# A change to a kernel

A Trainium2 kernel in Tile. Each change is traced through the code before it is run; then its result is given, and at the end why.

## The inputs

From the reference program:

~~~python
D_MODEL = 1024
BATCH = 1
SEQ = 1024
DEPTH = 1
HEAD_DIM = 64
ATTN_HEADS = 8
ATTN_W = ATTN_HEADS * HEAD_DIM
CONV_W = 256
MEM_HEADS = 4
MEM_W = MEM_HEADS * HEAD_DIM
MIX_W = ATTN_W + CONV_W + MEM_W
N_MEM = 256
DILATED_PATTERNS = ((128, 1), (512, 4), (2048, 16))
ROPE_THETA = 500000.0
ROT_DIM = HEAD_DIM // 4
CONV_K = 31
FFN_CONV_K = 3
D_FF = 2816
IN_COLS = 3 * ATTN_W + 2 * CONV_W + MEM_W
SPLITS = (ATTN_W, 2 * ATTN_W, 3 * ATTN_W, 3 * ATTN_W + 2 * CONV_W)
NORM_EPS = 1e-6
NEG_INF = -1e30
kernel_name = "hybrid_dilated_conformer_memory_block"
_drawn_inputs = setup_inputs
def setup_inputs(seed: int = 0) -> dict:
    key = jax.random.key(seed)
    ks = jax.random.split(key, 24)
    f32 = jnp.float32
    def nrm(k, shape, scale):
        return jax.random.normal(k, shape, f32) * scale
    def gain(k, shape):
        return 1.0 + 0.02 * jax.random.normal(k, shape, f32)
    offsets = jax.random.randint(ks[2], (BATCH, 1), 0, 1024, dtype=jnp.int32)
    positions = (jnp.arange(SEQ, dtype=jnp.int32)[None, :] + offsets).astype(jnp.int32)
    return {
        "x": nrm(ks[0], (BATCH, SEQ, D_MODEL), 1.0),
        "mem": nrm(ks[1], (BATCH, N_MEM, D_MODEL), 1.0),
        "positions": positions,
        "mix_norm_g": gain(ks[3], (DEPTH, D_MODEL)),
        "mem_norm_g": gain(ks[4], (DEPTH, D_MODEL)),
        "w_in": nrm(ks[5], (DEPTH, D_MODEL, IN_COLS), D_MODEL ** -0.5),
        "w_mem_kv": nrm(ks[6], (DEPTH, D_MODEL, 2 * MEM_W), D_MODEL ** -0.5),
        "q_norm_g": gain(ks[7], (DEPTH, HEAD_DIM)),
        "k_norm_g": gain(ks[8], (DEPTH, HEAD_DIM)),
        "mq_norm_g": gain(ks[9], (DEPTH, HEAD_DIM)),
        "mk_norm_g": gain(ks[10], (DEPTH, HEAD_DIM)),
        "conv_dw_w": nrm(ks[11], (DEPTH, CONV_K, CONV_W), CONV_K ** -0.5),
        "conv_dw_b": nrm(ks[12], (DEPTH, CONV_W), 0.02),
        "conv_ln_g": gain(ks[13], (DEPTH, CONV_W)),
        "conv_ln_b": nrm(ks[14], (DEPTH, CONV_W), 0.02),
        "w_out": nrm(ks[15], (DEPTH, MIX_W, D_MODEL), MIX_W ** -0.5),
        "ffn_norm_g": gain(ks[16], (DEPTH, D_MODEL)),
        "w_up": nrm(ks[17], (DEPTH, D_MODEL, 2 * D_FF), D_MODEL ** -0.5),
        "ffn_dw_w": nrm(ks[18], (DEPTH, FFN_CONV_K, 2 * D_FF), FFN_CONV_K ** -0.5),
        "ffn_dw_b": nrm(ks[19], (DEPTH, 2 * D_FF), 0.02),
        "w_down": nrm(ks[20], (DEPTH, D_FF, D_MODEL), D_FF ** -0.5),
    }
def setup_inputs(seed=0):
    import zlib
    import numpy as np
    out = dict(_drawn_inputs(seed))
    spreads = {}
    factors = {'mix_norm_g': 7.666,
     'mem_norm_g': 8.0,
     'q_norm_g': 8.0,
     'k_norm_g': 8.0,
     'mq_norm_g': 8.0,
     'mk_norm_g': 8.0,
     'conv_dw_b': 33.774,
     'conv_ln_g': 39.736,
     'conv_ln_b': 43.016,
     'ffn_norm_g': 14.155,
     'ffn_dw_b': 14.051}
    for name, (base, spread) in spreads.items():
        noise = np.random.default_rng([zlib.crc32(name.encode()), seed]).standard_normal(out[name].shape)
        drawn = base * np.exp(spread * noise) if base else spread * noise
        out[name] = __import__('jax').numpy.asarray(drawn.astype(out[name].dtype))
    for name, factor in factors.items():
        out[name] = (out[name] * factor).astype(out[name].dtype)
    return out
~~~

## The kernel

This version passes the check below. Parts that the changes do not touch are left out, as marked.

~~~python
from fractions import Fraction
import numpy as np
import concourse.bass as bass
import concourse.tile as tile
from concourse import mybir
F = mybir.dt.float32
R = mybir.dt.float32r
I32 = mybir.dt.int32
AF = mybir.ActivationFunctionType
OP = mybir.AluOpType
AX = mybir.AxisListType.X
PSUM = bass.MemoryType.PSUM
DRAM = bass.MemoryType.DRAM
S, D = 1024, 1024
NT = S // 128
KT = D // 128
FF = 2816
NF = FF // 128
EPS = 1e-6
MAGIC = 12582912.0
BIG, RAW, SC, TAPS = 16, 4, 2, (0, 3)
ROUNDS = [[4, 5, 0], [1, 6, 7], [2, 3]]
def constants():
# ... lines 24 to 37 left out
    parts = []
# ... lines 39 to 44 left out
    row = np.tile(np.r_[inv, np.array(parts, np.float32)], (128, 1))
    c["small"] = np.concatenate([np.eye(128, dtype=np.float32), row], axis=1)
    return c
class Steps:
    def __init__(self):
        self.kinds, self.left, self.freed, self.work = {}, {}, [], []
    def kind(self, name, pool, count, tag=None, bufs=None):
        self.kinds[name] = pool, tag or name, bufs or count
        self.left[name] = count
    def new(self, name, shape, dtype=F):
        while not self.left[name]:
            yield
        self.left[name] -= 1
        pool, tag, bufs = self.kinds[name]
        return pool.tile(shape, dtype, name=name, tag=tag, bufs=bufs)
    def several(self, n, name, shape, dtype=F):
        tiles = []
        for _ in range(n):
            tiles.append((yield from self.new(name, shape, dtype)))
        return tiles
    def free(self, *names):
        self.freed += names
    def start(self, *work):
        self.work += work
    def tick(self):
        for name in self.freed:
            self.left[name] += 1
        self.freed = []
        done = [w for w in self.work[:] if next(w, self) is self]
        self.work = [w for w in self.work if w not in done]
def block(tc, a, out):
    nc = tc.nc
    pe, act, dve, pool, sp = nc.tensor, nc.scalar, nc.vector, nc.gpsimd, nc.sync
    def f32(ap):
        return ap.bitcast(F)
    def passes(n):
        return [(k, i, j) for k in n for i, j in ((0, 0), (0, 1), (1, 0))]
    def natural(t):
        return t.rearrange("p (q s r) -> p q r s", r=4, s=16)
    def classed(t):
        return t.rearrange("p (q r s) -> p q r s", r=4, s=16)
    cpool = tc.alloc_tile_pool(name="consts", bufs=1)
    dpool = tc.alloc_tile_pool(name="scratch", bufs=1, space=DRAM)
    small = cpool.tile([128, 141], F, name="small")
    ident, inv, tau = small[:, 0:128], small[:, 128:136], small[:, 136:141]
    sp.dma_start(small, a["c_small"])
    identr = cpool.tile([128, 128], R, name="identr")
    dve.tensor_copy(identr, ident)
    expo = cpool.tile([128, 4], F, name="expo")
    pool.memset(expo, -0.5)
    def rsqrt(dst, src, scale):
        pool.tensor_scalar(dst, src, scale, EPS, OP.mult, OP.add)
        pool.tensor_tensor(dst, dst, expo[:, : dst.shape[1]], OP.pow)
    qk_d = [dpool.tile([128, 4, S], F, name=f"qk_d{p}") for p in range(4)]
    v_d = [dpool.tile([S, 4, 128], F, name=f"v_d{c}") for c in range(2)]
    vr_d = [dpool.tile([4, 256, 4, 128], F, name=f"vr_d{c}") for c in range(2)]
    qm_d = dpool.tile([128, 4, S], F, name="qm_d")
    km_d = dpool.tile([128, 4, 256], F, name="km_d")
    vm_d = dpool.tile([256, 4, 128], F, name="vm_d")
    m_d = dpool.tile([128, 8, 2, S], F, name="m_d")
    stored = {}
    def count(key):
        stored[key] = stored.get(key, 0) + 1
    st = Steps()
    psp = tc.alloc_tile_pool(name="psum", bufs=1, space=PSUM)
    for name, n in (("proj", 2), ("turn", 2), ("s", 2), ("o", 1), ("z", 1)):
        st.kind(name, psp, n)
    at = tc.alloc_tile_pool(name="attention", bufs=1, side="right")
    for name, n in (("early", BIG), ("qk", 4), ("prob", 5), ("v", 2), ("pt", 2), ("u", 1), ("mx_part", 2)):
        st.kind(name, at, n, "big", BIG)
    for name, n in (("pairs", 1), ("qe", 1), ("stat", 2), ("z1", 1), ("z2", 1), ("w", 1), ("wd", 1), ("w2", 1),
                    ("rows", 1), ("wc", 1)):
        st.kind(name, at, n)
    masks = at.tile([128, 4, 256], F, name="masks")
    zero = at.tile([128, 1], F, name="zero")
    pool.memset(zero, 0.0)
    mixed, kind_of = {}, {4: "mx_a", 5: "mx_a", 0: "mx_a", 1: "mx_b", 2: "mx_b", 3: "mx_a", 6: "mx_a", 7: "mx_a"}
    def new_mixed(k):
        store = not st.left.get(kind_of[k])
        parts = yield from st.several(2, "mx_part" if store else kind_of[k], [128, S], R)
        return parts, store
    def finish_mixed(k, parts, store):
        if store:
            for i, t in enumerate(parts):
                sp.dma_start(m_d[:, k, i], f32(t))
            st.free("mx_part", "mx_part")
        else:
            mixed[k] = parts
        count(("mixed", k))
    def scores(t, ps, mask, nm, den):
        dve.tensor_tensor_reduce(t, ps, mask, -0.125, 3.0e38, OP.add, OP.min, nm)
        act.activation(t, t, AF.Exp, bias=nm, scale=-1.0, accum_out=den)
    def scores_of(n, blocks):
        probs, waiting = [], []
        for u in range(0, n + 2, 2):
            for x in waiting:
                scores(*x)
            if waiting:
                st.free("s")
                waiting = []
            if u < n:
                if u % 4 == 0:
                    prob = yield from st.new("prob", [128, 4, 256])
                ps = yield from st.new("s", [128, 2, 256])
                for i in range(2):
                    q, ks, mask, nm, den = blocks(u + i)
                    for j in range(2):
                        pe.matmul(ps[:, i], q, ks[j], start=(j == 0), stop=(j == 1))
                    waiting.append((prob[:, u % 4 + i], ps[:, i], mask, nm, den))
                    probs.append(prob[:, u % 4 + i])
                yield
        return probs
    def turned(blocks):
        hl = None
        for g in range(0, 12, 4):
            if g:
                if hl is None:
                    hl = yield from st.several(2, "pt", [128, 8, 128], R)
                hi, lo = (t[:, g - 4 : g] for t in hl)
                act.activation(hi, ps, AF.Copy)
                dve.tensor_tensor(lo, ps, f32(hi), OP.subtract)
                st.free("turn")
            if g < 8:
                ps = yield from st.new("turn", [128, 4, 128])
# ... lines 169 to 172 left out
    def gather(ps, terms):
        n = len(terms)
        for i, (c0, c1, val, pr) in enumerate(terms):
            pe.matmul(ps[:, c0:c1], val, pr, start=(i == 0), stop=(i == n - 1))
    def split_mixed(k, parts, src, cut=slice(None)):
        hi, lo = (t[:, cut] for t in parts)
        act.activation(natural(hi), classed(src), AF.Copy)
        yield
        dve.tensor_tensor(natural(lo), classed(src), f32(natural(hi)), OP.subtract)
    def softmax_weights(stat, probs, order, ready):
        z1 = yield from st.new("z1", [16, 2, 8, 8])
# ... lines 184 to 190 left out
        for g in range(2):
            for b in range(8):
                pe.matmul(ps[0:16, 128 * g + 16 * b : 128 * g + 16 * b + 16], ident[:, 16 * b : 16 * b + 16],
                          stat[:, g], start=True, stop=True)
        yield
        l1 = ps[0:16, 0:128].rearrange("p (b t j) -> p t j b", t=2, j=8)
# ... lines 197 to 235 left out
        yield
        for n, u in enumerate(order):
            pool.tensor_scalar(probs[u], probs[u], wc[:, u : u + 1], 0.0, OP.mult, OP.add)
            if n % SC == SC - 1:
# ... lines 240 to 242 left out
    def head(h):
        p, o = h // 2, h % 2
        while stored.get(("qk", p), 0) < NT:
            yield
        q, k, ks, qc = yield from st.several(4, "qk", [128, S], R)
        sp.dma_start(f32(q), qk_d[p][:, o])
        sp.dma_start(f32(k), qk_d[p][:, 2 + o])
# ... lines 250 to 261 left out
        def blocks(n):
# ... lines 263 to 270 left out
            else:
                if u == 0:
                    st.free("qk", "qe")
                c, r = u // 4, u % 4
                q_ap = qc[:, r, 128 * c : 128 * c + 128]
# ... lines 276 to 278 left out
        probs = yield from scores_of(16, blocks)
        st.free("qk", "qk", "qk")
        if h < 7:
            st.start(head(h + 1))
        ready = [0]
        order = [*range(8), 8, 9, 12, 13, 10, 11, 14, 15]
        st.start(softmax_weights(stat, probs, order, ready))
        while stored.get(("v", h // 4), 0) < NT:
            yield
        vn, vc = yield from st.several(2, "v", [128, NT, 128], R)
        sp.dma_start(f32(vn), v_d[h // 4][:, h % 4].rearrange("(b p) d -> p b d", p=128))
        sp.dma_start(f32(vc), vr_d[h // 4][:, :, h % 4].rearrange("r (c p) d -> p (r c) d", p=128))
# ... lines 291 to 307 left out
        for j in range(4):
# ... lines 309 to 319 left out
            if j != 2:
                st.free(*["prob"] * (1 if j < 2 else 2))
            terms = []
            if j < 2:
# ... lines 324 to 333 left out
            gather(ps, terms)
            st.free("pt", "pt")
            if j == 1 or j == 3:
                st.free("v")
# ... lines 338 to 343 left out
        to, frm = (64, 0) if h % 2 else (0, 64)
# ... lines 345 to 355 left out
    def memory_heads(p):
# ... lines 357 to 369 left out
        parts, store = yield from new_mixed(6 + p)
        for half in range(2):
            pairs = yield from st.new("pairs_m", [128, 512])
            for o in range(2):
                stat = yield from st.new("stat_m", [128, 3, 4])
                def blocks(u):
                    c0 = 512 * half + 128 * u
                    return (qs[o][:, c0 : c0 + 128], [kms[o][:, i] for i in range(2)], zero.to_broadcast([128, 256]),
                            stat[:, 0, u : u + 1], stat[:, 1, u : u + 1])
                prob = yield from scores_of(4, blocks)
                yield
                dve.reciprocal(stat[:, 2], stat[:, 1])
                yield
                for u in range(4):
                    pool.tensor_scalar(prob[u], prob[u], stat[:, 2, u : u + 1], 0.0, OP.mult, OP.add)
                yield
                st.free("stat_m")
                hl = yield from turned([prob[u][:, 128 * k : 128 * k + 128] for k in range(2) for u in range(4)])
                st.free("prob")
                ps = yield from st.new("o", [128, 512])
                gather(ps, [(0, 512, vms[o][:, k], part[:, 4 * k : 4 * k + 4]) for k in range(2) for part in hl])
                st.free("pt", "pt")
                yield
                to, frm = (64, 0) if o else (0, 64)
                dst = pairs[to : to + 64]
                act.activation(dst, ps[frm : frm + 64], AF.Copy)
                yield
                dve.tensor_tensor(dst, ps[to : to + 64], dst, OP.add)
                st.free("o")
            yield
            yield from split_mixed(6 + p, parts, pairs, slice(512 * half, 512 * half + 512))
            st.free("pairs_m")
        st.free("q_m", "km", "vm", "q_m", "km", "vm")
        yield
        finish_mixed(6 + p, parts, store)
        if p == 0:
            st.start(memory_heads(1))
    pw = tc.alloc_tile_pool(name="projections", bufs=1)
    for name, n in (("w_raw", 2), ("w_hi", 8), ("w_lo", 8)):
        st.kind(name, pw, n)
    with tc.tile_pool(name="p1", bufs=1, side="right") as p1:
        for name, n in (("raw", RAW), ("sq", 1), ("s4", 2), ("r4", 2),
                        ("t1", 1), ("t2", 1), ("hl", 2), ("out", 3), ("conv", 3), ("st6", 2), ("mv", 2), ("rv", 2)):
            st.kind(name, p1, n)
        hnT = [[pw.tile([128, 4, KT, 128], R, name=f"hnT{h}{i}") for i in range(2)] for h in range(2)]
        def by_row(src, name):
            t = yield from st.new("early", [128, D])
            sp.dma_start(t, bass.AP(tensor=src.tensor, offset=0, ap=[[0, 128], [1, D]]))
            return t
        class Chunk:
            def __init__(self, src, c0, n=1, step=256):
                self.src, self.c0, self.n, self.step, self.parts = src, c0, n, step, {}
        def load_chunks(chunks):
            for c in chunks:
                w = 256 // c.n
                for k2 in range(KT // 2):
                    raw = yield from st.new("w_raw", [128, 2, 256])
                    for k in range(2):
                        rows = c.src[256 * k2 + 128 * k : 256 * k2 + 128 * k + 128]
                        sp.dma_start(raw[:, k].rearrange("p (n w) -> p n w", n=c.n),
                                     bass.AP(tensor=rows.tensor, offset=rows.offset + c.c0,
                                             ap=[[rows.shape[1], 128], [c.step, c.n], [1, w]]))
                    st.start(split_chunk(c, k2, raw))
                    yield
        def split_chunk(c, k2, raw):
            yield
            yield
            hi = yield from st.new("w_hi", [128, 2, 256], R)
            lo = yield from st.new("w_lo", [128, 2, 256], R)
            act.activation(hi, raw, AF.Copy)
            yield
            pool.tensor_tensor(lo, raw, f32(hi), OP.subtract)
            st.free("w_raw")
            for k in range(2):
                c.parts[2 * k2 + k] = hi[:, k], lo[:, k]
        ss = p1.tile([128, 16], F, name="ss")
        rs = p1.tile([128, 16], F, name="rs")
        def norm_rows(src, g, col, parts, by_class):
            xn = yield from st.new("early", [128, D])
            act.activation(xn, src, AF.Square, accum_out=ss[:, col : col + 1])
            yield
            rsqrt(rs[:, col : col + 1], ss[:, col : col + 1], 1.0 / D)
            yield
            dve.scalar_tensor_tensor(xn, src, rs[:, col : col + 1], g, OP.mult, OP.mult)
            st.free("early")
            yield
            for half in range(2):
                ps = yield from st.new("s", [128, 4, 128])
                for k in range(4):
                    c0 = 128 * (4 * half + k)
                    pe.transpose(ps[:, k], xn[:, c0 : c0 + 128], ident)
                if half:
                    st.free("early")
                st.start(evacuate_rows(ps, col, *(t[:, 4 * half : 4 * half + 4] for t in parts), by_class))
                yield
        def evacuate_rows(ps, col, hi, lo, by_class):
            if by_class:
                ps = ps.rearrange("p k (e s r) -> p (k e) r s", r=4, s=16)
                hi, lo = (t.rearrange("p k (e r s) -> p (k e) r s", r=4, s=16) for t in (hi, lo))
            act.activation(hi, ps, AF.Copy)
            dve.tensor_tensor(lo, ps, f32(hi), OP.subtract)
            st.free("s")
            count(("norm", col))
            yield
        memT = [[], []]
        xs = []
        def load_x():
            for b in range(NT):
                t = yield from st.new("early", [128, D])
                sp.dma_start(t, a["x"][0, 128 * b : 128 * b + 128, :])
                xs.append(t)
                yield
        def norms():
            g = yield from by_row(a["mix_norm_g"], "g_mix")
            for b in range(NT):
                while len(xs) <= b:
                    yield
                yield from norm_rows(xs[b], g, b, [t[:, b % 4] for t in hnT[b // 4]], True)
            st.free("early")
            ms = []
            for t in range(2):
                m = yield from st.new("early", [128, D])
                sp.dma_start(m, a["mem"][0, 128 * t : 128 * t + 128, :])
                ms.append(m)
                for i in range(2):
                    memT[t].append((yield from st.new("early", [128, KT, 128], R)))
            g = yield from by_row(a["mem_norm_g"], "g_mem")
            yield
            yield
            for t in range(2):
                yield from norm_rows(ms[t], g, 8 + t, memT[t], False)
            st.free("early")
        rot_c = p1.tile([128, 8, 16], F, name="rot_c")
        rot_s = p1.tile([128, 8, 16], F, name="rot_s")
        def rotary():
            room = yield from st.new("early", [128, 1024])
            posr, posf = room[0:8, 0:128].bitcast(I32), room[0:8, 128:256]
            posT, ang, ang_h, ang_l = room[:, 256:264], room[:, 264:328], room[:, 328:392], room[:, 392:456]
            tot, sc = (room[:, c : c + 128].rearrange("p (i n) -> p i n", i=2) for c in (456, 584))
            touch = room[:, 712:713]
            sp.dma_start(posr, a["positions"].rearrange("o (b p) -> (o b) p", p=128))
            act.activation(touch, expo[:, 0:1], AF.Sin)
            dve.tensor_copy(posf.rearrange("p (e r s) -> p e r s", e=2, r=4),
                            posr.rearrange("p (e s r) -> p e r s", e=2, r=4))
            ps = yield from st.new("z", [128, 512])
            pe.transpose(ps[:, :8], posf, ident[:8, :8])
            dve.tensor_copy(posT, ps[:, :8])
            st.free("z")
            dve.tensor_tensor(ang.rearrange("p (b f) -> p b f", f=8),
                              posT[:, :, None].to_broadcast([128, 8, 8]),
                              inv[:, None, :].to_broadcast([128, 8, 8]), OP.mult)
            dve.tensor_scalar(ang_l, ang, 4097.0, 0.0, OP.mult, OP.add)
            dve.tensor_tensor(ang_h, ang_l, ang, OP.subtract)
            dve.tensor_tensor(ang_h, ang_l, ang_h, OP.subtract)
            dve.tensor_tensor(ang_l, ang, ang_h, OP.subtract)
            turn = yield from st.new("early", [128, 10, 64])
            whole = yield from st.new("early", [128, 10, 64])
            for i, part in enumerate((ang_h, ang_l)):
                dve.tensor_tensor(turn[:, 5 * i : 5 * i + 5],
                                  part[:, None, :].to_broadcast([128, 5, 64]),
                                  tau[:, :, None].to_broadcast([128, 5, 64]), OP.mult)
            yield
            def fraction(t, w):
                for _ in range(2):
                    dve.tensor_scalar(w, t, MAGIC, MAGIC, OP.add, OP.subtract)
                    dve.tensor_tensor(t, t, w, OP.subtract)
                    yield
            yield from fraction(turn, whole)
            dve.tensor_tensor(turn[:, 0:5], turn[:, 0:5], turn[:, 5:10], OP.add)
            dve.tensor_tensor(turn[:, 1:3], turn[:, 1:3], turn[:, 3:5], OP.add)
            dve.tensor_tensor(turn[:, 1], turn[:, 1], turn[:, 2], OP.add)
            dve.tensor_tensor(tot[:, 0], turn[:, 0], turn[:, 1], OP.add)
            dve.tensor_scalar(tot[:, 1], tot[:, 0], 1.0, 0.25, OP.mult, OP.add)
            yield from fraction(tot, whole[:, 0:2])
            dve.tensor_scalar(tot, tot, -0.5, 0.5, OP.max, OP.min)
            yield
            act.activation(sc, tot, AF.Sin, scale=6.2831845)
            yield
            sin, cos = (sc[:, i].rearrange("p (b f) -> p b f", f=8) for i in range(2))
            pool.tensor_scalar(rot_c[:, :, 0:8], cos, 1.0, 0.0, OP.mult, OP.add)
            pool.tensor_scalar(rot_c[:, :, 8:16], cos, 1.0, 0.0, OP.mult, OP.add)
            pool.tensor_scalar(rot_s[:, :, 0:8], sin, 1.0, 0.0, OP.mult, OP.add)
            pool.tensor_scalar(rot_s[:, :, 8:16], sin, -1.0, 0.0, OP.mult, OP.add)
            st.free("early", "early", "early")
            count("rotary")
        gains = p1.tile([128, 4, 64], F, name="gains")
        cwT = p1.tile([128, 2, 34], F, name="cwT")
        def small_constants():
            for i, g in enumerate(("q_norm_g", "k_norm_g", "mq_norm_g", "mk_norm_g")):
                sp.dma_start(gains[:, i], bass.AP(tensor=a[g].tensor, offset=0, ap=[[0, 128], [1, 64]]))
            cw = yield from st.new("early", [34, 256])
            sp.dma_start(cw[0:31], a["conv_dw_w"][0])
            sp.dma_start(cw[31:32], a["conv_dw_b"])
            sp.dma_start(cw[32:33], a["conv_ln_g"])
            sp.dma_start(cw[33:34], a["conv_ln_b"])
            yield
            yield
            yield
            ps = yield from st.new("z", [128, 2, 256])
            for i in range(2):
                pe.transpose(ps[:, i, :34], cw[:, 128 * i : 128 * i + 128], ident[:34, :34])
            yield
            dve.tensor_copy(cwT, ps[:, :, :34])
            st.free("z", "early")
            for i, m in enumerate(("m1", "m1e", "m2a", "m2b")):
                sp.dma_start(masks[:, i], a["c_" + m])
        def heads(ps, g, rot, dst, key):
            raw = yield from st.new("raw", [128, 4, 64])
            sq = yield from st.new("sq", [128, 4, 64])
            act.activation(raw.rearrange("p h d -> p (h d)"), ps[:, :256], AF.Copy)
            act.activation(sq, raw, AF.Square)
            st.free("proj")
            yield
            s4 = yield from st.new("s4", [128, 4])
            r4 = yield from st.new("r4", [128, 4])
            dve.tensor_reduce(s4, sq, AX, OP.add)
            st.free("sq")
            yield
            rsqrt(r4, s4, 1.0 / 64)
            st.free("s4")
            yield
            for h in range(4):
                dve.scalar_tensor_tensor(raw[:, h], raw[:, h], r4[:, h : h + 1], gains[:, g[h]], OP.mult, OP.mult)
            st.free("r4")
            yield
            if rot is not None:
                while not stored.get("rotary"):
                    yield
                t1 = yield from st.new("t1", [128, 4, 16])
                t2 = yield from st.new("t2", [128, 4, 16])
                c16, s16 = (t[:, rot : rot + 1, :].to_broadcast([128, 4, 16]) for t in (rot_c, rot_s))
                pool.tensor_tensor(t1, raw[:, :, 0:16], c16, OP.mult)
                pool.tensor_tensor(t2, raw[:, :, 0:16], s16, OP.mult)
                pool.tensor_tensor(raw[:, :, 0:8], t1[:, :, 0:8], t2[:, :, 8:16], OP.add)
                pool.tensor_tensor(raw[:, :, 8:16], t1[:, :, 8:16], t2[:, :, 0:8], OP.add)
                st.free("t1", "t2")
            yield
            hl = yield from st.new("hl", [128, 4, 128], R)
            act.activation(hl[:, :, 0:64], raw, AF.Copy)
            yield
            dve.tensor_tensor(hl[:, :, 64:128], raw, f32(hl[:, :, 0:64]), OP.subtract)
            st.free("raw")
            yield
            pt = yield from st.new("turn", [128, 4, 128], R)
            for h in range(4):
                pe.transpose(pt[:, h], hl[:, h], identr)
            st.free("hl")
            yield
            t = yield from st.new("out", [128, 4, 128], R)
            act.activation(t, f32(pt), AF.Copy)
            st.free("turn", "out")
            sp.dma_start(dst, f32(t))
            count(key)
        def values(ps, dst, by_class, key):
            v = yield from st.new("out", [128, 4, 128], R)
            src = ps[:, :256].rearrange("p (h d) -> p h d", d=64)
            act.activation(v[:, :, 0:64], src, AF.Copy)
            yield
            dve.tensor_tensor(v[:, :, 64:128], src, f32(v[:, :, 0:64]), OP.subtract)
            st.free("proj", "out")
            sp.dma_start(dst, f32(v))
            for e, rows in enumerate(by_class):
                sp.dma_start(rows, f32(v[64 * e : 64 * e + 64]))
            count(key)
        def done_qk(p):
            return lambda t, ps: heads(ps, (0, 0, 1, 1), t, qk_d[p][:, :, 128 * t : 128 * t + 128], ("qk", p))
        def done_v(c):
            return lambda t, ps: values(ps, v_d[c][128 * t : 128 * t + 128],
                                        [vr_d[c][:, 32 * t + 16 * e : 32 * t + 16 * e + 16] for e in range(2)], ("v", c))
        def done_qm(t, ps):
            return heads(ps, (2,) * 4, None, qm_d[:, :, 128 * t : 128 * t + 128], "qm")
        def done_km(t, ps):
            return heads(ps, (3,) * 4, None, km_d[:, :, 128 * t : 128 * t + 128], "km")
        def done_vm(t, ps):
            return values(ps, vm_d[128 * t : 128 * t + 128], [], "vm")
# ... lines 645 to 659 left out
        def rows_times(c, done):
            for t in range(NT):
                yield from tile_times([x[:, t % 4] for x in hnT[t // 4]], t, t, c, done, t == NT - 1)
        PAD = 15
        conv_in, conv = {}, {}
        def gated_units(i, c):
# ... lines 666 to 668 left out
            for half in range(2):
                pss = []
                for part in (1, 0):
                    ps = yield from st.new("proj", [128, 512])
                    pss.append(ps)
                    for k, u, v in passes(range(KT)):
                        while k not in c.parts:
                            yield
                        pe.matmul(ps, c.parts[k][u][:, 128 * part : 128 * part + 128],
                                  hnT[half][v][:, :, k],
                                  start=(k == 0 and u == 0 and v == 0), stop=(k == KT - 1 and u == 1))
                        if k % 2 and u == 1 and half and part == 0:
# ... lines 681 to 688 left out
        def gate(ps, sg):
            act.activation(sg, ps, AF.Sigmoid)
            st.free("proj")
            yield
        def gated(i, half, pss, sg):
            dst = conv_in[i][:, PAD + 512 * half : PAD + 512 * half + 512]
            dve.tensor_tensor(natural(dst), classed(pss[1]), classed(sg), OP.mult)
            st.free("proj", "out")
            if half:
                st.start(conv_taps(i))
            yield
        def conv_taps(i):
# ... lines 701 to 703 left out
            for k in range(31):
                src, w = conv_in[i][:, k : k + S], cwT[:, i, k : k + 1]
                if k == 0:
                    dve.tensor_scalar(acc, src, w, cwT[:, i, 31:32], OP.mult, OP.add)
                else:
                    dve.scalar_tensor_tensor(acc, src, w, acc, OP.mult, OP.add)
                for _ in range(1 + (k % 3 < TAPS[i])):
                    yield
            st.free("conv")
            count("conv")
            if i:
                st.start(conv_norm(0, "z"), conv_norm(1, "turn"))
        def conv_norm(first, kind):
            for b in range(first, NT, 2):
                cut = slice(128 * b, 128 * b + 128)
                ps = yield from st.new(kind, [128, 256])
                for i in range(2):
                    pe.transpose(ps[:, 128 * i : 128 * i + 128], conv[i][:, cut], ident)
                yield
                st6 = yield from st.new("st6", [128, 6])
                mv = yield from st.new("mv", [128, 2])
                rv = yield from st.new("rv", [128, 1])
                xh = yield from st.new("raw", [128, 256])
                dve.bn_stats(st6, ps)
                dve.bn_aggr(mv, st6)
                rsqrt(rv, mv[:, 1:2], 1.0)
                yield
                dve.tensor_scalar(xh, ps, mv[:, 0:1], rv, OP.subtract, OP.mult)
                st.free("st6", "mv", "rv")
                yield
                for i in range(2):
                    pe.transpose(ps[:, 128 * i : 128 * i + 128], xh[:, 128 * i : 128 * i + 128], ident)
                st.free("raw")
                yield
                for i in range(2):
                    act.activation(conv[i][:, cut], ps[:, 128 * i : 128 * i + 128], AF.Identity,
                                   scale=cwT[:, i, 32:33], bias=cwT[:, i, 33:34])
                st.free(kind)
                count("conv_norm")
            if first == 0:
                while stored["conv_norm"] < NT:
                    yield
                for i in range(2):
                    yield
                    act.activation(conv[i], conv[i], AF.Silu)
                    parts, store = yield from new_mixed(4 + i)
                    act.activation(parts[0], conv[i], AF.Copy)
                    yield
                    dve.tensor_tensor(parts[1], conv[i], f32(parts[0]), OP.subtract)
                    st.free("conv")
                    finish_mixed(4 + i, parts, store)
        w_in, w_kv = a["w_in"][0], a["w_mem_kv"][0]
        first = [Chunk(w_in, 0, 2, 512), Chunk(w_in, 1024)]
        kv = [Chunk(w_kv, 0), Chunk(w_kv, 256)]
        glu = [Chunk(w_in, 1536 + 128 * i, 2, 256) for i in range(2)]
        qk = [None] + [Chunk(w_in, 128 * p, 2, 512) for p in range(1, 4)]
        v1, qm = Chunk(w_in, 1280), Chunk(w_in, 2048)
        def projections():
            yield from rows_times(first[0], done_qk(0))
            yield from gated_units(0, glu[0])
            yield from gated_units(1, glu[1])
            st.start(head(0))
            yield from rows_times(first[1], done_v(0))
            for c, done in zip(kv, (done_km, done_vm)):
                for t in range(2):
                    yield from tile_times(memT[t], 8 + t, t, c, done, t == 1)
            for _ in range(4):
                st.free("early")
            yield from rows_times(qk[1], done_qk(1))
            yield from rows_times(v1, done_v(1))
            yield from rows_times(qk[2], done_qk(2))
            yield from rows_times(qk[3], done_qk(3))
            yield from rows_times(qm, done_qm)
        chunks = [first[0], *glu, first[1], *kv, qk[1], v1, qk[2], qk[3], qm]
        st.start(load_x(), norms(), load_chunks(chunks), rotary(), small_constants())
        for _ in projections():
            st.tick()
        pw.release()
        xpool = tc.alloc_tile_pool(name="resid", bufs=1)
        x_sb = [xpool.tile([128, D], F, name=f"x{b}") for b in range(NT)]
        p2 = tc.alloc_tile_pool(name="p2", bufs=1)
        for name, n in (("wo_raw", 1), ("wo_hi", 4), ("wo_lo", 4), ("mx_a", 6)):
            st.kind(name, p2, n)
        wo = {}
        def load_out(ks):
            for k in ks:
                raw = yield from st.new("wo_raw", [128, D])
                sp.dma_start(raw, a["w_out"][0, 128 * k : 128 * k + 128, :])
                st.start(split_out(k, raw))
        def split_out(k, raw):
            yield
            yield
            hi = yield from st.new("wo_hi", [128, D], R)
            lo = yield from st.new("wo_lo", [128, D], R)
            act.activation(hi, raw, AF.Copy)
            yield
            pool.tensor_tensor(lo, raw, f32(hi), OP.subtract)
            st.free("wo_raw")
            wo[k] = hi, lo
        def load_mixed(k):
            while not stored.get(("mixed", k)) or not st.left.get(kind_of[k]):
                if k in mixed:
                    return
                yield
            if k in mixed:
                return
            parts = []
            for part in range(2):
                t = yield from st.new(kind_of[k], [128, S], R)
                sp.dma_start(f32(t), m_d[:, k, part])
                parts.append(t)
            mixed[k] = parts
        def out_projection(ks):
            for k in ks:
                while k not in wo or k not in mixed or not stored.get(("mixed", k)):
                    yield
            for t in range(NT):
                for half in range(2):
                    ps = yield from st.new("proj", [128, 512])
                    for n, (k, i, j) in enumerate(passes(ks)):
                        pe.matmul(ps, mixed[k][i][:, 128 * t : 128 * t + 128], wo[k][j][:, 512 * half : 512 * half + 512],
                                  start=(n == 0), stop=(n == 3 * len(ks) - 1))
                        if n % 6 == 5 and n < 3 * len(ks) - 1:
                            yield
                    st.start(add_out(ps, x_sb[t][:, 512 * half : 512 * half + 512]))
                    yield
            for k in ks:
                st.free("wo_hi", "wo_lo", kind_of[k], kind_of[k])
        def add_out(ps, dst):
            dve.tensor_tensor(dst, ps, dst, OP.add)
            st.free("proj")
            yield
        def out_projections():
            for ks in ROUNDS:
                yield from out_projection(ks)
        def load_resid():
            for b in range(NT):
                sp.dma_start(x_sb[b], a["x"][0, 128 * b : 128 * b + 128, :])
                yield
        st.start(load_out(sum(ROUNDS, [])), *(load_mixed(k) for k in (4, 5, 0, 1, 2, 3, 6, 7)), load_resid())
        main = out_projections()
        while stored.get("qm", 0) < NT or not stored.get(("mixed", 5)):
            next(main)
            st.tick()
    p2b = tc.alloc_tile_pool(name="p2b", bufs=1)
    for name, n in (("mx_b", 4), ("q_m", 2), ("km", 2), ("vm", 2), ("pairs_m", 1), ("stat_m", 2)):
        st.kind(name, p2b, n)
    st.start(memory_heads(0))
    for _ in main:
        st.tick()
    st.tick()
    for p in (p2b, p2):
        p.release()
    at.release()
    psp.release()
    with (
        tc.tile_pool(name="p3", bufs=1, reuse_waits="tile") as p3,
        tc.tile_pool(name="p3r", bufs=1, reuse_waits="tile", side="right") as p3r,
        tc.tile_pool(name="ps3", bufs=1, space=PSUM, reuse_waits="tile") as ps3,
    ):
        g_ffn = p3.tile([128, D], F, name="g_ffn")
        sp.dma_start(g_ffn, bass.AP(tensor=a["ffn_norm_g"].tensor, offset=0, ap=[[0, 128], [1, D]]))
        fw = p3.tile([2 * NF, 4, 128], F, name="fw", tag="y", bufs=4)
        sp.dma_start(fw[:, 0:3], a["ffn_dw_w"][0].rearrange("k (t p) -> t k p", p=128))
        sp.dma_start(fw[:, 3], a["ffn_dw_b"].rearrange("o (t p) -> (o t) p", p=128))
        fwT = p3.tile([128, 4, 2 * NF], F, name="fwT")
        ps = ps3.tile([128, 4, 128], F, name="ps_n", tag="n", bufs=2)
# ... lines 871 to 873 left out
        hT = [p3r.tile([128, NT, KT, 128], R, name=f"hT{i}") for i in range(2)]
        ss2 = p3.tile([128, NT], F, name="ss2")
        for t in range(NT):
            xn = p3.tile([128, D], F, name="xn2", tag="y", bufs=4)
            col = ss2[:, t : t + 1]
            act.activation(xn, x_sb[t], AF.Square, accum_out=col)
            rsqrt(col, col, 1.0 / D)
            dve.scalar_tensor_tensor(xn, x_sb[t], col, g_ffn, OP.mult, OP.mult)
            for half in range(2):
                ps = ps3.tile([128, 4, 128], F, name="ps_n", tag="n", bufs=2)
# ... lines 884 to 889 left out
        def up(ct):
            raw = p3.tile([128, KT, 128], F, name="up_raw", tag="up_raw", bufs=2)
            sp.dma_start(raw, a["w_up"][0][:, 128 * ct : 128 * ct + 128].rearrange("(k p) c -> p k c", p=128))
            w = [p3.tile([128, KT, 128], R, name=nm, tag=nm, bufs=2) for nm in ("up_hi", "up_lo")]
            act.activation(w[0], raw, AF.Copy)
            pool.tensor_tensor(w[1], raw, f32(w[0]), OP.subtract)
            ps = ps3.tile([128, S], F, name="ps_up", tag="up", bufs=2)
# ... lines 897 to 900 left out
            y = p3.tile([128, S], F, name="y", tag="y", bufs=4)
# ... lines 902 to 906 left out
        def gated(ct):
            fg = up(ct)
            act.activation(fg, fg, AF.Silu)
            fu = up(NF + ct)
            dve.tensor_tensor(fg, fg, fu, OP.mult)
            hi, lo = (p3.tile([128, S], R, name=nm, tag=nm, bufs=4) for nm in ("g_hi", "g_lo"))
            act.activation(hi, fg, AF.Copy)
            dve.tensor_tensor(lo, fg, f32(hi), OP.subtract)
            return hi, lo
        def down_weights(ct):
            raw = p3.tile([128, D], F, name="dn_raw", tag="dn_raw", bufs=2)
            sp.dma_start(raw, a["w_down"][0, 128 * ct : 128 * ct + 128, :])
            w = [p3.tile([128, D], R, name=nm, tag=nm, bufs=3) for nm in ("dn_hi", "dn_lo")]
            act.activation(w[0], raw, AF.Copy)
            pool.tensor_tensor(w[1], raw, f32(w[0]), OP.subtract)
            return w
        def down(gs, cts, last):
            ws = [down_weights(ct) for ct in cts]
            for t in range(NT):
                for half in range(2):
                    ps = ps3.tile([128, 512], F, name="ps_dn", tag="dn", bufs=2)
                    for n, (k, i, j) in enumerate(passes(range(len(cts)))):
                        pe.matmul(ps, gs[k][i][:, 128 * t : 128 * t + 128], ws[k][j][:, 512 * half : 512 * half + 512],
                                  start=(n == 0), stop=(n == 3 * len(cts) - 1))
                    dst = x_sb[t][:, 512 * half : 512 * half + 512]
                    dve.tensor_tensor(dst, ps, dst, OP.add)
                if last:
                    sp.dma_start(out[128 * t : 128 * t + 128, :], x_sb[t])
        before = None
        for c in range(NF // 2):
            cts = [2 * c, 2 * c + 1]
            gs = [gated(ct) for ct in cts]
            if before:
                down(*before, False)
            before = (gs, cts)
        down(*before, True)
    xpool.release()
    dpool.release()
    cpool.release()
def kernel(**inputs):
# ... lines 947 to 949 left out
    arrays.update({"c_" + name: np.ascontiguousarray(x) for name, x in constants().items()})
    nc = bacc.Bacc("TRN2", target_bir_lowering=False, num_devices=1)
    aps = {
        name: nc.dram_tensor(name, x.shape, mybir.dt.from_np(x.dtype), kind="ExternalInput").ap()
        for name, x in arrays.items()
    }
    out = nc.dram_tensor("out", (S, D), F, kind="ExternalOutput").ap()
    with tile.TileContext(nc, schedule_with_timeline_sim=True) as tc:
        block(tc, aps, out)
    r = run_bass_kernel_spmd(nc, [arrays], core_ids=[0])
    return r.results[0]["out"].reshape(1, S, D)
~~~

## The check

Each version is built for the chip and then run in the instruction-level simulator with its race detector on. The run must end, and the outputs must be finite and agree with the reference within bounds. A version can fail by a data race, a semaphore race, a deadlock, NaN or inf, wrong values, a read of memory that it has not written, or a refusal by the build. The simulator fills memory that was never written with NaN and refuses most reads of bytes that still belong to an earlier tile. Tile gives a tile its slot at its first write; tiles of one tag take their slots in the order in which the code first writes them, while other ready work may be reordered; a deadlock over slots is found when the kernel is built.

## Change 1, to the kernel above

~~~diff
--- before.py
+++ after.py
@@ -110,7 +110,7 @@
     for name, n in (("proj", 2), ("turn", 2), ("s", 2), ("o", 1), ("z", 1)):
         st.kind(name, psp, n)
     at = tc.alloc_tile_pool(name="attention", bufs=1, side="right")
-    for name, n in (("early", BIG), ("qk", 4), ("prob", 5), ("v", 2), ("pt", 2), ("u", 1), ("mx_part", 2)):
+    for name, n in (("early", BIG), ("x", 3), ("qk", 4), ("prob", 5), ("v", 2), ("pt", 2), ("u", 1), ("mx_part", 2)):
         st.kind(name, at, n, "big", BIG)
     for name, n in (("pairs", 1), ("qe", 1), ("stat", 2), ("z1", 1), ("z2", 1), ("w", 1), ("wd", 1), ("w2", 1),
                     ("rows", 1), ("wc", 1)):
@@ -444,14 +444,14 @@
                 c.parts[2 * k2 + k] = hi[:, k], lo[:, k]
         ss = p1.tile([128, 16], F, name="ss")
         rs = p1.tile([128, 16], F, name="rs")
-        def norm_rows(src, g, col, parts, by_class):
+        def norm_rows(src, kind, g, col, parts, by_class):
             xn = yield from st.new("early", [128, D])
             act.activation(xn, src, AF.Square, accum_out=ss[:, col : col + 1])
             yield
             rsqrt(rs[:, col : col + 1], ss[:, col : col + 1], 1.0 / D)
             yield
             dve.scalar_tensor_tensor(xn, src, rs[:, col : col + 1], g, OP.mult, OP.mult)
-            st.free("early")
+            st.free(kind)
             yield
             for half in range(2):
                 ps = yield from st.new("s", [128, 4, 128])
@@ -473,18 +473,19 @@
             yield
         memT = [[], []]
         xs = []
-        def load_x():
-            for b in range(NT):
-                t = yield from st.new("early", [128, D])
+        def load_x(first, n):
+            for b in range(first, first + n):
+                t = yield from st.new("x", [128, D])
                 sp.dma_start(t, a["x"][0, 128 * b : 128 * b + 128, :])
                 xs.append(t)
-                yield
         def norms():
             g = yield from by_row(a["mix_norm_g"], "g_mix")
+            yield
+            st.start(rotary())
             for b in range(NT):
                 while len(xs) <= b:
                     yield
-                yield from norm_rows(xs[b], g, b, [t[:, b % 4] for t in hnT[b // 4]], True)
+                yield from norm_rows(xs[b], "x", g, b, [t[:, b % 4] for t in hnT[b // 4]], True)
             st.free("early")
             ms = []
             for t in range(2):
@@ -496,18 +497,20 @@
             g = yield from by_row(a["mem_norm_g"], "g_mem")
             yield
             yield
+            st.start(small_constants())
             for t in range(2):
-                yield from norm_rows(ms[t], g, 8 + t, memT[t], False)
+                yield from norm_rows(ms[t], "early", g, 8 + t, memT[t], False)
             st.free("early")
         rot_c = p1.tile([128, 8, 16], F, name="rot_c")
         rot_s = p1.tile([128, 8, 16], F, name="rot_s")
+        room = at.tile([128, 1024], F, name="room", tag="big", bufs=BIG)
+        st.left["early"] -= 1
+        sp.dma_start(room[0:8, 0:128].bitcast(I32), a["positions"].rearrange("o (b p) -> (o b) p", p=128))
         def rotary():
-            room = yield from st.new("early", [128, 1024])
             posr, posf = room[0:8, 0:128].bitcast(I32), room[0:8, 128:256]
             posT, ang, ang_h, ang_l = room[:, 256:264], room[:, 264:328], room[:, 328:392], room[:, 392:456]
             tot, sc = (room[:, c : c + 128].rearrange("p (i n) -> p i n", i=2) for c in (456, 584))
             touch = room[:, 712:713]
-            sp.dma_start(posr, a["positions"].rearrange("o (b p) -> (o b) p", p=128))
             act.activation(touch, expo[:, 0:1], AF.Sin)
             dve.tensor_copy(posf.rearrange("p (e r s) -> p e r s", e=2, r=4),
                             posr.rearrange("p (e s r) -> p e r s", e=2, r=4))
@@ -775,7 +778,7 @@
             yield from rows_times(qk[3], done_qk(3))
             yield from rows_times(qm, done_qm)
         chunks = [first[0], *glu, first[1], *kv, qk[1], v1, qk[2], qk[3], qm]
-        st.start(load_x(), norms(), load_chunks(chunks), rotary(), small_constants())
+        st.start(load_x(0, 1), load_chunks(chunks), norms(), load_x(1, 7))
         for _ in projections():
             st.tick()
         pw.release()
~~~

### Trace

**Step 1, the hunks in order.**
- Hunk 1 adds kind `"x"` with count 3, on tag `"big"` with bufs 16.
- Hunk 2 gives `norm_rows` a `kind` argument and frees that kind instead of `"early"`.
- Hunk 3 makes `load_x(first, n)` draw from `"x"`, without its `yield`. `norms` now starts `rotary()` one tick after loading the gain row.
- Hunk 4 moves `st.start(small_constants())` into `norms`, after the eight x rows and the two mem loads. It also allocates `room` [128, 1024] F directly on tag `"big"`, lowers `st.left["early"]` to 15, and issues the positions DMA at once.
- Hunk 5 starts `load_x(0, 1), load_chunks(chunks), norms(), load_x(1, 7)`. `rotary()` and `small_constants()` leave this list.

The bodies of `tile_times`, `conv_taps` and `head` are partly left out.

**Step 2, slots of tag `big`.** Can the early phase need more than 16 at once? During the x rows it holds 3 `x`, `g` 1, `xn` 1, `room` 1, and `turn` and `whole` 2, which makes 8. During the mem rows it holds `ms` 2, `memT` 4, `g` 1, `xn` 1, `cw` 1, plus 3 if rotary is unfinished, which makes 12. Both are below 16. The tag keeps 16 slots of 4096 bytes, so no space is added.

**Step 3, counters.** `room` takes one `early` by `st.left["early"] -= 1`, and rotary still ends with `st.free("early", "early", "early")` for room, turn and whole. That balances at 16. An x row frees `"x"` and then `"early"` for `xn`. A mem row frees `"early"` twice, once for `ms` and once for `xn`. All of these balance.

**Step 4, order of the x rows.** Could `xs` come out of order with two loaders? At tick 1 the list order runs `load_x(0, 1)` first, which appends block 0 and ends. `load_x(1, 7)` follows, appends blocks 1 and 2, and then waits at `while not self.left[name]` until row 0 frees its tile. The order stays 0 to 7, and `while len(xs) <= b` guards each use.

**Step 5, positions and rotary.** The DMA writes `room[0:8, 0:128]`, and rotary reads it later through `posr`, under the same tile. Columns 128:256 (8 rows), 256:264 and the rest are written by rotary itself before they are read. `touch` is written only by the activation. Readers of `rot_c` and `rot_s` in `heads` wait on `while not stored.get("rotary")`, and that count is still made at rotary's end. This closes.

**Step 6, what `small_constants` writes.** It issues the DMAs into `gains`, fills `cw`, copies into `cwT`, and loads `masks`. No `count` is made there, so no reader can wait for it in the emission. Tile derives dependencies from the order in which the code is emitted, so each write must be emitted before its reader. Before the change the `gains` DMAs were emitted in tick 1. When are they emitted now?

**Step 7, tick of the `gains` DMAs.**
- `norms` allocates `g` in tick 1 and yields.
- Tick 2 starts row 0: `xn` and the Square. Tick 3 does rsqrt. Tick 4 does the multiply and the free. Tick 5 does half 0, and tick 6 does half 1.
- Row 1 starts at tick 7, so each row costs at least five ticks. Row b starts no earlier than 2 + 5b. Middle row 4 starts at 22, and last row 7 starts at 37.
- The code after the loop runs at tick 42 or later. Two more `yield`s make it 44, where `st.start(small_constants())` appends the work.
- `tick` iterates over the copy `self.work[:]`, so the first `sp.dma_start(gains[:, i], ...)` comes at tick 45 or later.

**Step 8, tick of the first `gains` read.** The reader is `dve.scalar_tensor_tensor(raw[:, h], raw[:, h], r4[:, h : h + 1], gains[:, g[h]], ...)` in `heads`. It comes before the wait on `"rotary"`, and is reached through `rows_times(first[0], done_qk(0))` at t = 0.
- Chunk `first[0]`: `w_raw` has 2 buffers, so k2 = 0 and 1 are loaded in ticks 1 and 2.
- `split_chunk` of k2 = 0 runs in ticks 2 to 5 and gives parts 0 and 1 at tick 5. k2 = 1 gives its parts at tick 6.
- The freed raws allow k2 = 2 at tick 6 and k2 = 3 at tick 7. Their parts arrive at ticks 10 and 11.
- Row 0's evacuation `count(("norm", 0))` comes at about tick 7.
- So all operands of tile t = 0 exist at about tick 11.

**Step 9, can the hidden `tile_times` delay the read past tick 45?** The tile needs 8 x 3 = 24 matmuls per `passes(range(KT))`. Even a yield after every one of them, begun only at tick 11, ends at about tick 35. After that `heads` needs raw and square, then s4, then rsqrt, then the multiply, which is four ticks and gives about 40. A likelier pace puts the read near tick 20. The `raw`, `sq`, `s4` and `r4` kinds are free for the first tile. The body is left out, but no printed line makes t = 0 wait for row 7 or for the mem loads. `rows_times` takes t in order.

**Step 10, what the read meets.** `gains` is allocated by `p1.tile`, and no printed line writes it before this read. Its four DMAs are emitted later, so Tile can order them only behind the read. For tiles t = 0 and at least the next few, VectorE reads bytes no instruction has written. The rotary guard does not help, since it sits after the multiply and counts other tiles. The values would be NaN fill, and the read itself is refused first.

**Step 11, the remaining moved readers.** `cwT` is read in `conv_taps`, started by the second half of `gated_units`. That comes after all eight `first[0]` tiles, so row 7 (tick 42 or so) lies behind it. The write of `cwT` follows tick 45 by four ticks or so, and 48 matmuls per half, across the two parts, lie between, so it probably comes first. `masks` are read in `head(0)`, after both gated units, and are written a little after `cwT`. Neither adds a likelier fault.

**Step 12, weighing.** Slots, counters, the x order and the positions DMA hold. The fault is in the emission order of `gains`: first read by about tick 20 (at the latest about 40), first write at 45 or later. It does not depend on hardware timing. The forecast is a read of never-written memory. The one reservation is the unseen pace of `tile_times`.

Verdict before the run: it reads memory that it has not written, or goes out of bounds (chance of passing: 5 in 100).

### Result

The version read memory that it had not written, or went out of bounds.

~~~text
RuntimeError: Attempt to read data for sbuf tensor gains_103 (id: 20) accessed memory that's uninitialized
~~~

## Trying a fix

Steps 6 to 10 found this fault: `gains_103` (id 20) in the message is `gains`, read by `heads` before its moved DMAs are emitted. The repair must emit those four loads before tile 0's multiply; the start of `norms` does, leaving the convolution constants and masks late.

~~~diff
--- before.py
+++ after.py
@@ -482,4 +482,6 @@
             g = yield from by_row(a["mix_norm_g"], "g_mix")
             yield
+            for i, name in enumerate(("q_norm_g", "k_norm_g", "mq_norm_g", "mk_norm_g")):
+                sp.dma_start(gains[:, i], bass.AP(tensor=a[name].tensor, offset=0, ap=[[0, 128], [1, 64]]))
             st.start(rotary())
             for b in range(NT):
@@ -559,6 +561,4 @@
         cwT = p1.tile([128, 2, 34], F, name="cwT")
         def small_constants():
-            for i, g in enumerate(("q_norm_g", "k_norm_g", "mq_norm_g", "mk_norm_g")):
-                sp.dma_start(gains[:, i], bass.AP(tensor=a[g].tensor, offset=0, ap=[[0, 128], [1, 64]]))
             cw = yield from st.new("early", [34, 256])
             sp.dma_start(cw[0:31], a["conv_dw_w"][0])
~~~

The four `gains` DMAs are now emitted in tick 2, before row 0 is normalised, so every multiply in `heads` follows them. No tile or count is added. The remaining risk is `cwT`, written near tick 49: its first reader needs row 7, counted near tick 42, then tile 7 and both halves of `gated_units(0, ...)`. With only two `proj` buffers that likely comes later, but the hidden pace leaves some doubt. `masks` are read later still. Chance of passing: 86 in 100.

The patched version passed the check.

The run confirms that the four DMAs, emitted in tick 2, precede the reads; the patched version was not run on a chip. The patch cures the fault and gives up only the late start of these loads. The top of `norms`, before its first `yield`, would serve too. The forecast rested on hidden pace for `cwT` to be written before its first read; that holds in this run, but the margin in ticks is not shown.

## Why change 1 failed

The deciding rule comes from Tile's dependency tracking: a write emitted after a read is ordered behind it and never feeds it. Before the change, `small_constants()` stood in the first `st.start`, so tick 1 emitted the loads; no `stored` key protected them. A chip (not run) would be harmed too: the early query and key tiles would be scaled by whatever those bytes held.

The trace in hindsight. Steps 6 to 10 decided the case, and they hold. The slot sums of 8 and 12 and the balance 15 - 2 + 3 = 16 hold as well.

Step 9 rested on the left-out `tile_times`, and its "near tick 20" was a guess. The result confirms that a read came before the write, but not at which tick. Step 11 left `cwT` at "probably" and expected no fault from `masks`. The patched version keeps both in the late `small_constants`, and its pass settles that doubt for the simulator.

To carry over. When the start of a generator that fills tiles is moved later in a tick-driven kernel, list every tile it writes and check that each write is still emitted before its first reader. Where neither the order of the code nor a wait, such as one for a `stored` key set with or after the write, holds the reader behind the write, only the pace of the ticks decides that order, so compare the two ticks.
